# A change to a kernel

A Trainium2 kernel in Tile. Each change is traced through the code before it is run; then its result is given, and at the end why.

## The inputs

From the reference program:

~~~python
D_MODEL = 2048
BATCH = 1
SEQ = 256
DEPTH = 1
DEC_BATCH = 1
DEC_SEQ = 32
PAST_LEN = 512
CHUNK = 64
D_POOL = 1024
POOL_WINDOWS = (2, 4, 8, 16)
N_POOL_GROUPS = 4
POOL_GROUP = D_POOL // N_POOL_GROUPS
POOL_HIST = max(POOL_WINDOWS) - 1
D_SSD = 2048
SSD_HEAD_DIM = 64
SSD_HEADS = D_SSD // SSD_HEAD_DIM
SSD_GROUPS = 2
HEADS_PER_GROUP = SSD_HEADS // SSD_GROUPS
D_STATE = 128
SSD_CONV = 4
CONV_DIM = D_SSD + 2 * SSD_GROUPS * D_STATE
D_MIX = D_POOL + D_SSD
D_IN_PROJ = D_POOL + D_SSD + CONV_DIM + SSD_HEADS
D_FF = 5632
FFN_CONV = 3
EPS = 1e-6
kernel_name = "pool_ssd_hybrid_streaming_step"
_drawn_inputs = setup_inputs
def setup_inputs(seed: int = 0) -> dict:
    key = jax.random.key(seed)
    ks = jax.random.split(key, 32)
    f32 = jnp.float32
    nrm = lambda k, shape, sc: jax.random.normal(k, shape, f32) * sc
    gain = lambda k, shape: 1.0 + 0.1 * jax.random.normal(k, shape, f32)
    dt0 = jnp.exp(jax.random.uniform(ks[10], (DEPTH, SSD_HEADS), f32, np.log(1e-3), np.log(1e-1)))
    return {
        "x_prompt": nrm(ks[0], (BATCH, SEQ, D_MODEL), 1.0),
        "x_sample": nrm(ks[1], (DEC_BATCH, DEC_SEQ, D_MODEL), 1.0),
        "cache_pool": nrm(ks[2], (DEPTH, DEC_BATCH, POOL_HIST, D_POOL), 1.0),
        "state_ssd_conv": nrm(ks[3], (DEPTH, DEC_BATCH, SSD_CONV - 1, CONV_DIM), 1.0),
        "state_ssd": nrm(ks[4], (DEPTH, DEC_BATCH, SSD_HEADS, SSD_HEAD_DIM, D_STATE), 0.1),
        "state_ffn_conv": nrm(ks[5], (DEPTH, DEC_BATCH, FFN_CONV - 1, 2 * D_FF), 1.0),
        "norm_mix_pre": gain(ks[6], (DEPTH, D_MODEL)),
        "w_in": nrm(ks[7], (DEPTH, D_MODEL, D_IN_PROJ), D_MODEL ** -0.5),
        "w_pool": nrm(ks[8], (DEPTH, N_POOL_GROUPS, POOL_GROUP, POOL_GROUP), POOL_GROUP ** -0.5),
        "pool_scale": gain(ks[9], (DEPTH, D_POOL)),
        "ssd_conv_w": nrm(ks[11], (DEPTH, SSD_CONV, CONV_DIM), SSD_CONV ** -0.5),
        "ssd_conv_b": nrm(ks[12], (DEPTH, CONV_DIM), 0.02),
        "ssd_dt_bias": dt0 + jnp.log(-jnp.expm1(-dt0)),
        "ssd_a_log": jnp.log(jax.random.uniform(ks[13], (DEPTH, SSD_HEADS), f32, 1.0, 16.0)),
        "ssd_d": gain(ks[14], (DEPTH, SSD_HEADS)),
        "ssd_norm": gain(ks[15], (DEPTH, D_SSD)),
        "w_out": nrm(ks[16], (DEPTH, D_MIX, D_MODEL), D_MIX ** -0.5),
        "norm_mix_post": gain(ks[17], (DEPTH, D_MODEL)),
        "norm_ffn_pre": gain(ks[18], (DEPTH, D_MODEL)),
        "w_up": nrm(ks[19], (DEPTH, D_MODEL, 2 * D_FF), D_MODEL ** -0.5),
        "ffn_conv_w": nrm(ks[20], (DEPTH, FFN_CONV, 2 * D_FF), FFN_CONV ** -0.5),
        "ffn_conv_b": nrm(ks[21], (DEPTH, 2 * D_FF), 0.02),
        "w_down": nrm(ks[22], (DEPTH, D_FF, D_MODEL), D_FF ** -0.5),
        "norm_ffn_post": gain(ks[23], (DEPTH, D_MODEL)),
    }
def setup_inputs(seed=0):
    import zlib
    import numpy as np
    out = dict(_drawn_inputs(seed))
    spreads = {}
    factors = {'ffn_conv_b': 3.462}
    for name, (base, spread) in spreads.items():
        noise = np.random.default_rng([zlib.crc32(name.encode()), seed]).standard_normal(out[name].shape)
        drawn = base * np.exp(spread * noise) if base else spread * noise
        out[name] = __import__('jax').numpy.asarray(drawn.astype(out[name].dtype))
    for name, factor in factors.items():
        out[name] = (out[name] * factor).astype(out[name].dtype)
    return out
~~~

## The kernel

This version passes the check below. Parts that the changes do not touch are left out, as marked.

~~~python
from contextlib import ExitStack
import concourse.bass as bass
import concourse.tile as tile
from concourse import mybir
from concourse._compat import with_exitstack
from concourse.masks import make_identity
F32 = mybir.dt.float32
F32R = mybir.dt.float32r
AF = mybir.ActivationFunctionType
ALU = mybir.AluOpType
AX = mybir.AxisListType
PSUM = bass.MemoryType.PSUM
DRAM = bass.MemoryType.DRAM
P = 128
TC = {"schedule_with_timeline_sim": True}
D_MODEL = 2048
NP_ = 256
NS = 32
NT = NP_ + NS
D_POOL = 1024
D_SSD = 2048
CONV = 2560
HEADS = 32
D_FF = 5632
EPS = 1e-6
KD = D_MODEL // P
NX = D_SSD // P
NF = D_FF // P
NXC = CONV // P
NU = D_POOL // P
BLK = ((0, P), (P, P), (NP_, NS))
WINDOWS = (2, 4, 8, 16)
HALF = NF // 2
MW = 416
EVAC = 100
SUMS_AFTER = 2
XS_RATE = (0, 0, 1, 0, 1, 0, 1, 0)
Z_RATE = (1, 0, 1, 1, 0, 1, 1, 0)
TAIL = NT - P
NB = 768
NW = NB + HEADS
CHUNKS = ((0, 1), (1, 1), (2, 1), (3, 1), (4, 1), (5, 1), (6, 2), (8, 2), (10, 2), (12, 2), (14, 2))
BUSY = 11
TURNED = 6
PIECES = ((6, 4), (10, 6))
# ... lines 46 to 83 left out
):
    nc = tc.nc
    act, dve, pool, pe, sp = nc.scalar, nc.vector, nc.gpsimd, nc.tensor, nc.sync
    def rows(ap):
        return ap.rearrange("o (t p) -> (o t) p", p=P)
    def rows3(ap):
        return ap.rearrange("o r (t p) -> (o r t) p", p=P)
    def rows4(ap):
        return ap.rearrange("o b r (t p) -> (o b r t) p", p=P)
    const = ctx.enter_context(tc.tile_pool(name="const", bufs=1))
    wpool = ctx.enter_context(tc.tile_pool(name="wpool", bufs=4))
    apool = ctx.enter_context(tc.tile_pool(name="apool", bufs=16))
    bpool = ctx.enter_context(tc.tile_pool(name="bpool", bufs=20))
    acc_ps = ctx.enter_context(tc.tile_pool(name="acc_ps", bufs=5, space=PSUM))
    aux_ps = ctx.enter_context(tc.tile_pool(name="aux_ps", bufs=3, space=PSUM))
    dram = ctx.enter_context(tc.tile_pool(name="dram", bufs=1, space=DRAM))
    def aux(shape, name):
        return aux_ps.tile(shape, F32, tag="aux", name=name)
    def atile(name):
        return apool.tile([P, 2, NT], F32R, tag="a", name=name)
    def btile(name):
        return bpool.tile([P, NT], F32, tag="b", name=name)
    def split_from(a, src, scale=None):
        if scale is None:
            act.activation(a[:, 0, :], src, AF.Copy)
            dve.tensor_tensor(a[:, 1, :], src, a[:, 0, :].bitcast(F32), op=ALU.subtract)
        else:
            return (
                act.activation(a[:, 0, :], src, AF.Copy, scale=scale),
                dve.scalar_tensor_tensor(
                    a[:, 1, :], src, scale, a[:, 0, :].bitcast(F32), op0=ALU.mult, op1=ALU.subtract
                ),
            )
    ahead = [0]
    pin = tc.keep_in_program_order
    def fetch_w(view, kb, nk, c0, nc_):
        raw = wpool.tile([P, nk, nc_], F32, tag="raw", name="raw")
        with tc.high_priority(offset=ahead[0]):
            if view is win:
                for k0, k1, src in ((0, TURNED, win0),) + tuple((k, k + n, w) for (k, n), w in zip(PIECES, view)):
                    a, b = max(k0, kb), min(k1, kb + nk)
                    if a < b:
                        sp.dma_start(out=raw[:, a - kb : b - kb, :], in_=src[:, a - k0 : b - k0, c0 : c0 + nc_])
            else:
                sp.dma_start(out=raw, in_=view[:, kb : kb + nk, c0 : c0 + nc_])
        return raw
    def split_w(raw, kb, nk, nc_, after=()):
        out = []
        step = min(nk, 1024 // nc_)
        for k in range(0, nk, step):
            n = min(step, nk - k)
            hi = wpool.tile([P, n, nc_], F32R, tag="hi", name="whi")
            lo = wpool.tile([P, n, nc_], F32R, tag="lo", name="wlo")
# ... lines 137 to 143 left out
        return out
    def mm3(out, wh, wl, a, start, stop, then=lambda ins: ins):
        then(pe.matmul(out, wh, a[:, 0, :], start=start, stop=False))
        then(pe.matmul(out, wh, a[:, 1, :], start=False, stop=False))
        then(pe.matmul(out, wl, a[:, 0, :], start=False, stop=stop))
    def project(view, groups, acts, ksplit, before=None, done=None, spare=(), hold=(), behind=None, wait=()):
        n_all = sum(-(-w // P) for _, w in groups)
        accs = [acc_ps.tile([P, NT], F32, tag="acc", name="acc") for m in range(n_all - len(spare))]
        accs.extend(spare)
        k_first, k_last = ksplit[0][0], ksplit[-1][0] + ksplit[-1][1] - 1
        after = before(*ksplit[0]) if before else None
# ... lines 155 to 175 left out
    def blocks_out(d, t, src, pool_):
        s = pool_.tile([P, NT], F32, tag="blocks", bufs=1, name="blocks")
        dve.transpose(s, src)
        dv = d[:, t * P : (t + 1) * P].rearrange("(j r) (i f) -> i r j f", r=32, f=32)
        for i in range(4):
            sp.dma_start(out=dv[i], in_=s[32 * i : 32 * (i + 1), :].rearrange("r (j f) -> r j f", f=32))
    K16 = [(0, 8), (8, 8)]
    ones = const.tile([P, P], F32, name="ones")
    pool.memset(ones, 1.0)
    upool = ExitStack()
    up_ = upool.enter_context(tc.tile_pool(name="upool", bufs=1))
    start = ExitStack()
    xin = start.enter_context(tc.tile_pool(name="xin", bufs=1))
    busy = xin.tile([P, NT], F32R, name="busy")
    for o, n in BLK:
        pin(dve.tensor_copy(busy[:, o : o + n], ones[:, 0:n]))
    ident = const.tile([P, P], F32, name="ident")
    make_identity(nc, ident)
    x0 = [wpool.tile([P, TURNED * P], F32, tag="hi", name="x0") for b in range(2)]
    x0s = wpool.tile([NS, TURNED * P], F32, tag="lo", name="x0s")
    xt = xin.tile([P, 9, NS * (KD - TURNED)], F32, name="xt")
    win = [w_in[0, k * P : (k + n) * P, :].rearrange("(p j) w -> p j w", p=P) for k, n in PIECES]
    win0 = w_in[0, 0 : TURNED * P, :].rearrange("(k p) w -> p k w", p=P)
    O_Z, O_X = D_POOL, D_POOL + D_SSD
    O_B, O_DT = O_X + D_SSD, O_X + CONV
    raws = []
    def first_input(queue, b, c):
        pin(queue.dma_start(out=x0[b][:, c], in_=x_prompt[0, b * P : (b + 1) * P, c]))
    def columns_of(c):
        k, n = PIECES[c]
        return slice(NS * (k - TURNED), NS * (k - TURNED + n))
    def input_load(c):
        k, n = PIECES[c]
        f = slice(k * P, (k + n) * P)
        for i in range(4):
            pool.dma_start(
                out=xt[NS * i : NS * (i + 1), 0:8, columns_of(c)],
                in_=x_prompt[0, :, f].rearrange("(b t) (i w) -> i t b w", t=NS, i=4)[i],
            )
        for i in range(4):
            pool.dma_start(
                out=xt[NS * i : NS * (i + 1), 8, columns_of(c)], in_=x_sample[0, :, f].rearrange("t (i w) -> i t w", i=4)[i]
            )
    def piece(kb):
        c = int(kb >= PIECES[1][0])
        return c, kb - PIECES[c][0]
    def first_load(kb, n):
        raw = wpool.tile([P, n, NW], F32, tag="raw", name="raw")
        if kb < TURNED:
            src = win0[:, kb : kb + n]
        else:
            c, j = piece(kb)
            src = win[c][:, j : j + n]
        pin(sp.dma_start(out=raw[:, :, 2 * P :], in_=src[:, :, O_B : O_B + NW - 2 * P]))
        pin(sp.dma_start(out=raw[:, :, : 2 * P], in_=src[:, :, D_POOL - 2 * P : D_POOL]))
        raws.append(raw)
    g_mix_pre = const.tile([P, KD], F32, name="g0")
    g_in = xin.tile([TURNED, P], F32, name="g_in")
    pin(act.dma_start(out=g_in, in_=norm_mix_pre[0, 0 : TURNED * P].rearrange("(k p) -> k p", p=P)))
    for b in range(2):
        first_input(sp, b, slice(0, 2 * P))
    pin(act.dma_start(out=x0s, in_=x_sample[0, :, 0 : TURNED * P]))
# ... lines 238 to 243 left out
    tri = const.tile([P, P], F32, name="tri")
# ... lines 245 to 247 left out
    eps_t = const.tile([P, 1], F32, name="eps_t")
    pool.memset(eps_t, EPS)
    warm = const.tile([P, 1], F32, name="warm")
    pin(act.activation(warm, eps_t, AF.Copy))
    rec = const.tile([P, 16], F32, name="rec")
    for t in range(16):
        pool.memset(rec[:, t : t + 1], 1.0 / (t + 1))
    scan_one = const.tile([HEADS, NT], F32, name="scan_one")
# ... lines 256 to 258 left out
    sel = const.tile([HEADS, 2], F32, name="sel")
    pick = const.tile([HEADS, NX], F32, name="pick")
# ... lines 261 to 263 left out
    sel64 = const.tile([HEADS, 2, 64], F32, name="sel64")
    dve.tensor_copy(sel64, sel.unsqueeze(2).broadcast_to([HEADS, 2, 64]))
    NE = 4
    ebuf = []
    for i in range(NE):
        e = const.tile([P, 326], F32, name=f"ebuf{i}")
# ... lines 270 to 276 left out
    for i in range(4):
        e = up_.tile([P, 350], F32, name=f"ubuf{i}")
        pool.memset(e, 0.0)
        ubuf.append(e)
    pb_in = xin.tile([108, P], F32, name="pb_in")
# ... lines 282 to 285 left out
    pa_in = xin.tile([124, P], F32, name="pa_in")
# ... lines 287 to 292 left out
    pc_in = xin.tile([120, P], F32, name="pc_in")
    pool.dma_start(out=pc_in, in_=rows4(cache_pool))
    pf_in = xin.tile([NF * 2, 6, P], F32, name="pf_in")
# ... lines 296 to 300 left out
    hp = const.tile([HEADS, 3], F32, name="hp")
    for i, v in enumerate((ssd_dt_bias, ssd_a_log, ssd_d)):
        pool.dma_start(out=hp[:, i : i + 1], in_=v.rearrange("o h -> h o"))
    def columns(src, n, name, copy=None):
        o = const.tile([P, n], F32, name=name)
        p_ = aux([P, n], "pt")
        pin(pe.transpose(p_, src, ident[:n, :n]))
        if copy is None:
            pin(dve.tensor_copy(o, p_))
        else:
            copy.append((o, p_))
        return o
    xn = []
    xT = []
    xT_d = dram.tile([D_MODEL, NT], F32, name="xT_d")
    first = [aux([P, NT], "acc_x") for _ in range(2)]
    first += [acc_ps.tile([P, NT], F32, tag="acc", name="acc") for _ in range(5)]
    def keep_busy(n):
        for _ in range(n):
            pin(pe.matmul(first[1], busy[:, 0:P], busy, start=True, stop=True))
# ... lines 321 to 323 left out
    ssum = xin.tile([P, 12], F32, name="ssum")
    junk = wpool.tile([P, TURNED * P], F32, tag="lo", name="junk")
    sel4 = xin.tile([P, NS], F32, name="sel4")
    dve.tensor_reduce(sel4, ident.rearrange("p (i t) -> p t i", i=4), axis=AX.X, op=ALU.add)
    spots = xin.tile([P, 9, NS], F32, name="spots")
    pf = const.tile([P, 6, NF * 2], F32, name="pf")
# ... lines 330 to 332 left out
    def turn_first(t):
        p_ = aux([P, NT], "pt")
        for b in range(2):
            pin(pe.transpose(p_[:, b * P : (b + 1) * P], x0[b][:, t * P : (t + 1) * P], ident))
            keep_busy(0 if t else 2)
        pin(pe.transpose(p_[:, NP_:], x0s[:, t * P : (t + 1) * P], ident[:NS, :NS]))
        return p_
    def prepare(i, p_=None):
        kb, n = CHUNKS[i]
        raw = raws.pop(0)
        w = xin.tile([P, n, 2 * NW + HEADS], F32R, tag="w", bufs=3, name="w")
        hi, lo = w[:, :, :NW], w[:, :, NW : 2 * NW]
        tiles = range(kb, kb + n)
# ... lines 346 to 389 left out
    SQUARES = {7: range(3), 8: range(3, 6), 9: range(6, 9)}
    early = ExitStack()
    early.enter_context(tc.high_priority(offset=2000))
    p_ = turn_first(0)
    keep_busy(3)
    ahead_w = [prepare(0, p_)]
    for i, (kb, n) in enumerate(CHUNKS):
        if TURNED <= i + 1 < len(CHUNKS):
            ahead_w.append(prepare(i + 1))
        if i == len(CHUNKS) - 1:
# ... lines 400 to 412 left out
            rstd = const.tile([P, NT], F32, tag="spread", bufs=3, name="rstd")
# ... lines 414 to 450 left out
    pah = const.tile([P, 100], F32, name="pah")
    act.activation(pah, pa[:, 0:100], AF.Copy, scale=0.5)
    p_scale = pa[:, 100:108]
    g_ssd = const.tile([P, NX], F32, name="g_ssd")
# ... lines 455 to 457 left out
    mp = mixer.enter_context(tc.tile_pool(name="mixer", bufs=1))
    sc_stage = const.tile([P, 2, 3, NXC], F32, name="sc_stage")
    np_stage = const.tile([P, 2, 15, NU], F32, name="np_stage")
# ... lines 461 to 465 left out
    def conv_in(i, p_):
        e = ebuf[n_conv[0] % NE]
        n_conv[0] += 1
        with tc.high_priority(offset=EVAC):
            dve.tensor_tensor(e[:, 3:259], p_[:, :NP_], rstd[:, :NP_], op=ALU.mult)
            dve.tensor_tensor(e[:, 262:294], p_[:, NP_:], rstd[:, NP_:], op=ALU.mult)
        pool.tensor_copy(e[:, 259:262], hist_c[:, :, i])
        return e
    def conv_out(i, e, out):
# ... lines 475 to 477 left out
        c = mp.tile([P, 291], F32, tag="conv", bufs=2, name="conv")
# ... lines 479 to 483 left out
        th = mp.tile([P, 291], F32, tag="tanh", bufs=2, name="tanh")
# ... lines 485 to 489 left out
    def pool_in(i, p_):
        u = u_of[i] = ubuf[n_u[0] % 4]
        n_u[0] += 1
        with tc.high_priority(offset=EVAC):
            dve.tensor_tensor(u[:, 15:271], p_[:, :NP_], rstd[:, :NP_], op=ALU.mult)
            dve.tensor_tensor(u[:, 286:318], p_[:, NP_:], rstd[:, NP_:], op=ALU.mult)
        pool.tensor_copy(u[:, 271:286], hist_u[:, :, i])
# ... lines 497 to 511 left out
    v = mp.tile([HEADS, NT], F32, tag="z", bufs=4, name="v")
    v_lo = mp.tile([HEADS, NT], F32, tag="sq", bufs=2, name="v_lo")
# ... lines 514 to 518 left out
    for i in range(2):
        pool_in(NU - 2 + i, first[i])
    xs_ps = [project(win, [(O_X, 256)], xn, K16, wait=last_split)]
    for t in range(KD):
        if t < TURNED:
# ... lines 524 to 528 left out
        pin(sp.dma_start(out=to, in_=xT[t]))
    xs_in = {}
    def htile(name, n=NT, tag=None):
        return mp.tile([HEADS, n], F32, tag=tag or name, name=name, bufs={"z": 4}.get(tag, 2) if tag else 1)
# ... lines 533 to 556 left out
    g = mp.tile([HEADS, 4, MW], F32, tag="m", bufs=2, name="g")[:, 0, :]
# ... lines 558 to 566 left out
    g_d = dram.tile([HEADS, MW], F32, name="g_d")
    sp.dma_start(out=g_d, in_=g)
# ... lines 569 to 572 left out
    tok = mp.tile([P, 3, 2, HEADS], F32, name="tok")
    tokd = const.tile([P, 3, HEADS], F32, name="tokd")
    for b, (o, go) in enumerate(((0, 0), (P, 256), (TAIL, MW - P))):
        p_ = aux([P, 3, HEADS], "ptok")
# ... lines 577 to 586 left out
    p_ = aux([P, 2 * NX], "phv")
    pe.matmul(p_, sel64.rearrange("h r q -> h (r q)"), hv, start=True, stop=True)
    dcol = const.tile([P, 2 * NX], F32, name="dcol")
# ... lines 590 to 595 left out
    b_d = dram.tile([NT, 2 * P], F32, name="b_d")
    cbt = mp.tile([P, 2, MW], F32, name="cbt")
    pool.memset(cbt, 0.0)
    for gi in range(2):
        blocks_out(b_d, gi, bc[gi], mp)
        p_ = aux([P, MW], "pcb")
# ... lines 602 to 609 left out
    h0v = state_ssd.rearrange("o b (t r) q n -> (r q) (o b t) n", r=2)
    hpv = new_ssd_p.rearrange("o b (t r) q n -> (r q) (o b t) n", r=2)
    hsv = new_ssd_s.rearrange("o b (t r) q n -> (r q) (o b t) n", r=2)
    xs = []
    ready = []
    def ssd_first(q):
        gb = mp.tile([P, 4, MW], F32, tag="gb", bufs=2, name="gb")
        pool.dma_start(out=gb, in_=g_d[4 * q : 4 * q + 4, :].unsqueeze(0).broadcast_to([P, 4, MW]))
        h0 = mp.tile([P, 2 * P], F32, tag="h0", bufs=2, name="h0")
# ... lines 619 to 623 left out
        h0t = mp.tile([P, 2, P], F32, tag="h0t", bufs=2, name="h0t")
        dve.transpose(h0t.rearrange("p i c -> p (i c)"), h0)
        ce = mp.tile([P, 4, NS], F32, tag="ce", bufs=2, name="ce")
        act.activation(ce, gb[:, :, 384:], AF.Exp)
        cs = bc[2 + q // 4][:, NP_:]
        dve.tensor_tensor(ce, ce, cs.unsqueeze(1).broadcast_to([P, 4, NS]), op=ALU.mult)
        ready.append((gb, h0t, ce))
    tokens = {}
    def ssd_tokens(q):
        xk = mp.tile([P, 3, 2 * P], F32, tag="xk", bufs=2, name="xk")
        c = slice(2 * q * P, (2 * q + 2) * P)
        pool.dma_start(out=xk[:, 0:2, :], in_=xs_d[:NP_, c].rearrange("(b p) c -> p b c", p=P))
        pool.dma_start(out=xk[:, 2, :], in_=xs_d[TAIL:, c])
        tokens[q] = xk
    def ssd_quad(q):
        gi = q // 4
# ... lines 640 to 643 left out
        xw = mp.tile([P, 3, 2 * P], F32, tag="xw", bufs=2, name="xw")
# ... lines 645 to 648 left out
        m = mp.tile([P, 4, MW], F32, tag="m", bufs=2, name="m")
# ... lines 650 to 678 left out
        for i in range(2):
            t = 2 * q + i
            dve.scalar_tensor_tensor(xs[t], xs[t], dcol[:, t : t + 1], ys[i], op0=ALU.mult, op1=ALU.add)
    def token_sums(p_, sq, first_, last_, pin=False):
        for b, o in enumerate((0, P, NT - P)):
            ins = pe.matmul(
                p_[:, b : b + 1], sq[:, o : o + P], ones[:, 0:1],
                start=first_ and b == 0, stop=last_ and b == 2, skip_group_check=True,
            )
            if pin:
                tc.keep_in_program_order(ins)
    def token_rstd(p_, scale, name):
        o = const.tile([P, 3], F32, tag="trs", bufs=2, name=name)
        act.activation(o, p_[:, 0:3], AF.Sqrt, bias=eps_t, scale=scale)
        dve.reciprocal(o, o)
        return o
    sums_at = []
    def spread(rs, name, pin=False, out=None):
        p_ = aux([P, NT], name) if out is None else out
        for b, (o, n) in enumerate(BLK):
            ins = pe.matmul(
                p_[:, o : o + n], rs[:, b : b + 1].broadcast_to([P, P]), ident[:, P - n :], start=True, stop=True
            )
            if pin:
                tc.keep_in_program_order(ins)
        return p_
    def rstd_all(sq, scale, name, pin=False):
        p_ = aux([P, NT], "psum_t")
        ins = pe.matmul(p_, ones, sq, start=True, stop=True)
        if pin:
            tc.keep_in_program_order(ins)
            sums_at.append(ins)
        with tc.high_priority(offset=800 if pin else 0):
            o = const.tile([P, NT], F32, tag="spread", bufs=3, name=name)
            act.activation(o, p_, AF.Sqrt, bias=eps_t, scale=scale)
            dve.reciprocal(o, o)
        return o
    def copy_out(p_, pool_, name):
        o = pool_.tile([P, NT], F32, tag="spread", bufs=3, name=name)
        act.activation(o, p_, AF.Copy)
        return o
    def sq_add(accum, src, pool_, first_):
        if first_:
            act.activation(accum, src, AF.Square)
        else:
            q = pool_.tile([P, NT], F32, tag="sq", bufs=2, name="sq")
            act.activation(q, src, AF.Square)
            pool.tensor_tensor(accum, accum, q, op=ALU.add)
    gsum = [mp.tile([P, NT], F32, tag="gsum", bufs=2, name="gsum") for _ in range(2)]
    zs = {}
    def gate_in(t, p_):
        z = mp.tile([P, NT], F32, tag="z", bufs=4, name="z")
        with tc.high_priority(offset=EVAC):
            dve.tensor_tensor(z, p_, rstd, op=ALU.mult)
        zs[t] = z
    def gate_silu(t):
        th = mp.tile([P, NT], F32, tag="tanh", bufs=2, name="tanh_z")
        act.activation(th, zs[t], AF.Tanh, scale=0.5)
        dve.scalar_tensor_tensor(zs[t], th, 1.0, zs[t], op0=ALU.add, op1=ALU.mult)
    def gate_mul(t):
        dve.tensor_tensor(xs[t], xs[t], zs[t], op=ALU.mult)
        sq_add(gsum[t // 8], xs[t], mp, t % 8 == 0)
    def xs_evac(i, ps):
        for j in range(2):
            xs_in[2 * i + j] = conv_in(2 * i + j, ps[j])
    def xs_conv(i):
        for j in range(2):
            o = btile("xs")
            conv_out(2 * i + j, xs_in[2 * i + j], o)
            blocks_out(xs_d, 2 * i + j, o, mp)
            xs.append(o)
    xs_d = dram.tile([NT, D_SSD], F32, name="xs_d")
    xs_evac(0, xs_ps[0])
    quads = list(range(NX // 2))
    gates = list(range(NX))
    done = [-1]
    rg = []
    def run_quads(n):
        for _ in range(n):
            if quads and 2 * quads[0] + 1 < len(xs):
                done[0] = 2 * quads[0] + 1
                ssd_quad(quads.pop(0))
    def run_gates():
        while gates and gates[0] in zs and gates[0] <= done[0]:
            gate_mul(gates.pop(0))
    for i in range(1, NX // 2):
        if XS_RATE[i]:
            ssd_tokens(quads[0])
        ps = project(win, [(O_X + 256 * i, 256)], xn, K16)
        xs_evac(i, ps)
        xs_conv(i - 1)
        run_quads(XS_RATE[i])
    for i in range(NX // 2):
        if Z_RATE[i]:
            ssd_tokens(quads[0])
        ps = project(win, [(O_Z + 256 * i, 256)], xn, K16)
        for j in range(2):
            gate_in(2 * i + j, ps[j])
        if i == 0:
            xs_conv(NX // 2 - 1)
        if i == 5:
            rg.append(rstd_all(gsum[0], 0.25 / 1024, "rg0"))
# ... lines 781 to 785 left out
        if i > 5:
            for t in range(4 * i - 24, 4 * i - 20):
                dve.tensor_tensor(xs[t], xs[t], rg[0], op=ALU.mult)
    run_quads(NX)
    run_gates()
    for i in (NU - 2, NU - 1):
        rows_ = mp.tile([P, 4, MW], F32, tag="m", bufs=2, name="win_m")
        u, cur = u_of[i], pool_window(i, (rows_[:, j, :318] for j in range(4)))
        for c in (slice(15, 271), slice(286, 318)):
            dve.scalar_tensor_tensor(
                u[:, c], cur[:, c], 1.0 / WINDOWS[i // 2], u[:, c], op0=ALU.mult, op1=ALU.subtract
            )
    assert not gates and not quads
    def state_out(stage, n, outs, pool_):
        for s in range(2):
            p_ = aux([n, P], "pso")
            pe.transpose(p_, stage[:, s, :], ident)
            o = pool_.tile([P, P], F32, tag="so", bufs=2, name="so")
            act.activation(o[:n, :], p_, AF.Copy)
            sp.dma_start(out=outs[s], in_=o[:n, :])
    ups = [project(win, [(512, 256)], xn, K16)]
    rg.append(rstd_all(gsum[1], 0.25 / 1024, "rg1"))
    mixer.close()
    outp = ExitStack()
    op_ = outp.enter_context(tc.tile_pool(name="outp", bufs=1))
    uin = {}
    mix = [None] * (NU + NX)
    def pool_tile(i):
        u = u_of[i]
        cur = pool_window(i, (op_.tile([P, 318], F32, tag="win", bufs=3, name="win") for _ in range(4)))
        w = WINDOWS[i // 2]
        d = op_.tile([P, NT], F32, tag="dpool", bufs=2, name="dpool")
        dve.scalar_tensor_tensor(d[:, :NP_], cur[:, 15:271], 1.0 / w, u[:, 15:271], op0=ALU.mult, op1=ALU.subtract)
        dve.scalar_tensor_tensor(d[:, NP_:], cur[:, 286:318], 1.0 / w, u[:, 286:318], op0=ALU.mult, op1=ALU.subtract)
        a = op_.tile([P, 2, NT], F32R, tag="du", bufs=4, name="du")
        split_from(a, d)
        uin[i] = a
    def pool_parts(i):
        a = op_.tile([P, 2, NT], F32R, tag="du", bufs=4, name="du")
        for o, n, c in ((0, NP_, 15), (NP_, NS, 286)):
            src = u_of[i][:, c : c + n]
            act.activation(a[:, 0, o : o + n], src, AF.Copy)
            dve.tensor_tensor(a[:, 1, o : o + n], src, a[:, 0, o : o + n].bitcast(F32), op=ALU.subtract)
        uin[i] = a
    wpv = w_pool.rearrange("o g (k p) c -> p (o g k) c", p=P)
    def pool_group(i):
        raw = fetch_w(wpv, 2 * i, 2, 0, 256)
        wq = split_w(raw, 0, 2, 256)[0]
        for j in range(2):
            o = aux([P, NT], "acc_x") if j else acc_ps.tile([P, NT], F32, tag="acc", name="acc")
            c = slice(j * P, (j + 1) * P)
            for k, hi, lo in wq:
                mm3(o, hi[:, c], lo[:, c], uin[2 * i + k], k == 0, k == 1)
            a = op_.tile([P, 2, NT], F32R, name=f"mixp{2 * i + j}")
            split_from(a, o, p_scale[:, 2 * i + j : 2 * i + j + 1])
            mix[2 * i + j] = a
    for n, i in enumerate((2, 1, 0)):
        ps = ups.pop() if n == 0 else project(win, [(256 * i, 256)], xn, K16)
        for j in range(2):
            pool_in(2 * i + j, ps[j])
        if n:
            pool_group(i + 2)
        for t in range(2 * i + 2, 2 * i + 4):
            if n:
                pool_tile(t)
            else:
                pool_parts(t)
        for t in range(8 + 3 * n, min(11 + 3 * n, NX)):
            tc.keep_in_program_order(dve.tensor_tensor(xs[t], xs[t], rg[1], op=ALU.mult))
    for t in range(NX):
        a = atile("mixs")
        split_from(a, xs[t], g_ssd[:, t : t + 1])
        mix[NU + t] = a
# ... lines 859 to 862 left out
    xT = op_.tile([P, KD, NT], F32, name="xT2")
    x1 = []
    msum = op_.tile([P, NT], F32, name="msum")
    p_m = aux([P, NT], "psum_m")
    tc.keep_in_program_order(act.activation(warm, eps_t, AF.Sqrt))
    last_sq = []
    def mix_out(p_):
        m = len(x1)
        o = btile("mg")
        if m < KD - 2:
            sq_add(msum, p_, op_, m == 0)
        else:
            q = op_.tile([P, NT], F32, name=f"msq{m}")
            with tc.high_priority(offset=400):
                act.activation(q, p_, AF.Square)
            last_sq.append(q)
        if m == KD - 1:
            for i, q in enumerate(last_sq):
                if i:
                    state_mm(LATE, *late_in[0], pin=True)
                tc.keep_in_program_order(pe.matmul(p_m, ones, q, start=False, stop=i == 1))
        act.activation(o, p_, AF.Copy, scale=g_mix_post[:, m : m + 1])
        x1.append(o)
    btok = op_.tile([P, 2, 3, P], F32, name="btok")
    for gi in range(2):
        c = slice(gi * P, (gi + 1) * P)
        sp.dma_start(out=btok[:, gi, 0:2, :], in_=b_d[:NP_, c].rearrange("(b p) c -> p b c", p=P))
        pool.memset(btok[: P - NS, gi, 2, :], 0.0)
        sp.dma_start(out=btok[P - NS :, gi, 2, :], in_=b_d[NP_:, c])
    def state_in(t, spare=False, ahead_=False):
        if spare:
            xw, a = btile("xw_p"), btile("xw_s")
            xp, xq, h = xw[:, : 2 * P], a[:, :P], a[:, P : 2 * P]
        else:
            a = atile("xw_a") if ahead_ else op_.tile([P, 2, NT], F32R, tag="du", bufs=4, name="xw")
            a = a.rearrange("p r c -> p (r c)").bitcast(F32)
            xp, xq, h = a[:, : 2 * P], a[:, 2 * P : 3 * P], a[:, 3 * P : 4 * P]
        c = slice(t * P, (t + 1) * P)
        w = tokd[:, :, 2 * t : 2 * t + 2]
        pool.dma_start(out=xp.rearrange("p (b c) -> p b c", b=2), in_=xs_d[:NP_, c].rearrange("(b p) c -> p b c", p=P))
        pool.dma_start(out=xq, in_=xs_d[TAIL:, c])
        pool.dma_start(out=h, in_=h0v[:, t, :])
        for x_, w_, n in ((xp, w[:, 0:2, :], 2), (xq, w[:, 2:3, :], 1)) if spare else ((a[:, : 3 * P], w, 3),):
            o = x_.rearrange("p (b r q) -> p b r q", b=n, r=2)
            dve.tensor_tensor(o, o, w_.unsqueeze(3).broadcast_to([P, n, 2, 64]), op=ALU.mult)
        dve.tensor_scalar(h, h, dcol[:, NX + t : NX + t + 1], None, op0=ALU.mult)
        return xp, xq, h
    def state_mm(t, xp, xq, h, pin=False):
        gi = t // 8
        st = acc_ps.tile([P, 2, P], F32, tag="acc", name="pst")
        for o, x_, b in ((0, xp[:, :P], 0), (0, xp[:, P:], 1), (1, xq, 2)):
            ins = pe.matmul(st[:, o, :], x_, btok[:, gi, b, :], start=b != 1, stop=b != 0)
            if pin:
                tc.keep_in_program_order(ins)
        ho = (
            op_.tile([P, 2 * NT], F32, tag=f"mixp{t - LATE}", bufs=1, name="ho")
            if pin else op_.tile([P, 318], F32, tag="win", bufs=3, name="ho")
        )[:, : 2 * P].rearrange("p (r c) -> p r c", r=2)
        act.activation(ho, st, AF.Copy)
        pool.tensor_tensor(ho[:, 1, :], ho[:, 1, :], h, op=ALU.add)
        sp.dma_start(out=hpv[:, t, :], in_=ho[:, 0, :])
        sp.dma_start(out=hsv[:, t, :], in_=ho[:, 1, :])
    LATE = NX - 8
    late_in = []
    def mix_before(g):
        def hook(kb, n):
            if g == 0 and kb == 0:
                pool_group(1)
                pool_group(0)
            if g == 7 and kb == 0:
                pe.matmul(p_m, ones, msum, start=True, stop=False)
        return hook
    for grp in ((0, 1), (2,), (3,), (4,), (5,), (6,), (7,)):
        project(
            wov, [(256 * c, 256) for c in grp], mix, [(8, 8), (16, 8), (0, 8)],
            mix_before(grp[0]), lambda m, p_: mix_out(p_),
        )
        if grp[0] < 6:
            for t in range(LATE * (grp[0] - 2) // 4, LATE * (grp[0] - 1) // 4) if grp[0] else ():
                state_mm(t, *state_in(t))
        elif grp[0] == 6:
            late_in[:] = [state_in(t, t >= LATE + 4) for t in range(LATE, NX - 2)]
        if grp[0] == 0:
            sp.dma_start(out=xT, in_=xT_d.rearrange("(k q) n -> q k n", q=P))
            state_out(sc_stage.rearrange("p s r t -> p s (r t)"), 60, (rows4(new_sconv_p), rows4(new_sconv_s)), op_)
        if grp[0] == 2:
            state_out(np_stage.rearrange("p s r t -> p s (r t)"), 120, (rows4(new_pool_p), rows4(new_pool_s)), op_)
    late_in += [state_in(t, ahead_=True) for t in range(NX - 2, NX)]
    rm = const.tile([P, NT], F32, tag="spread", bufs=3, name="rm")
    tc.keep_in_program_order(act.activation(rm, p_m, AF.Sqrt, bias=eps_t, scale=1.0 / D_MODEL))
    tc.keep_in_program_order(dve.reciprocal(rm, rm))
    for t in range(LATE + 1, NX):
        state_mm(t, *late_in[t - LATE], pin=True)
    up_acc = [aux([P, NT], "acc_x") for _ in range(2)]
    hn = []
    late = []
    xsum = op_.tile([P, NT], F32, name="xsum")
    squares = {}
    for s in range(KD + 2):
        if s < KD:
            tc.keep_in_program_order(dve.tensor_tensor(x1[s], x1[s], rm, op=ALU.mult))
            tc.keep_in_program_order(dve.tensor_tensor(x1[s], x1[s], xT[:, s, :], op=ALU.add))
        if 0 <= s - 1 < KD:
            t = s - 1
            a = atile("hn")
            hi = act.activation(a[:, 0, :], x1[t], AF.Copy, scale=g_ffn_pre[:, t : t + 1])
            lo = dve.scalar_tensor_tensor(
                a[:, 1, :], x1[t], g_ffn_pre[:, t : t + 1], a[:, 0, :].bitcast(F32),
                op0=ALU.mult, op1=ALU.subtract,
            )
            tc.keep_in_program_order(lo)
            if t == 0:
                late.extend((hi, lo))
            q = xsum if t == 0 else op_.tile([P, NT], F32, tag="sq", bufs=2, name="sq")
# ... lines 977 to 979 left out
        if 0 < s - 2:
            tc.keep_in_program_order(dve.tensor_tensor(xsum, xsum, squares.pop(s - 2), op=ALU.add))
    norm_2 = []
    x1d = dram.tile([NT, D_MODEL], F32, name="x1d")
# ... lines 984 to 986 left out
    fp = ffn.enter_context(tc.tile_pool(name="ffn", bufs=1))
    wuv = w_up.rearrange("o (k p) c -> p (o k) c", p=P)
    wdv = w_down.rearrange("o (k p) c -> p (o k) c", p=P)
    fc_stage = fp.tile([P, 2, 2, 2 * NF], F32, name="fc_stage")
    nconv = [0]
    def fconv(i, p_):
# ... lines 993 to 1002 left out
        c = fp.tile([P, 290], F32, tag="fc", bufs=6, name="fc")
        act.activation(c, e[:, 0:290], AF.Identity, bias=pf[:, 3, i : i + 1], scale=pf[:, 0, i : i + 1])
        for r_ in range(1, 3):
            dve.scalar_tensor_tensor(c, e[:, r_ : r_ + 290], pf[:, r_, i : i + 1], c, op0=ALU.mult, op1=ALU.add)
        return c
    f = []
    def finish_pair(cg, cv):
        act.activation(cg, cg, AF.Silu)
        fr = fp.tile([P, NT], F32, tag="fr", bufs=2, name="fr")
        dve.tensor_tensor(fr[:, :NP_], cg[:, :NP_], cv[:, :NP_], op=ALU.mult)
        dve.tensor_tensor(fr[:, NP_:], cg[:, 258:], cv[:, 258:], op=ALU.mult)
        a = fp.tile([P, 2, NT], F32R, tag="fa", bufs=23, name="fa")
        split_from(a, fr)
        f.append(a)
    conv_ = {}
    def up(tiles, spare=()):
        each = [(kind, j0 + i) for kind, j0, n in tiles for i in range(n)]
        waiting = []
        def out(m, p_):
            waiting.append((each[m], p_))
            if not norm_2 and m == SUMS_AFTER:
                norm_2.append(rstd_all(xsum, 1.0 / D_MODEL, "r2", pin=True))
            while norm_2 and waiting:
                (kind, j), p_ = waiting.pop(0)
                conv_[kind, j] = fconv(kind * NF + j, p_)
        project(
            wuv, [(kind * D_FF + j * P, n * P) for kind, j, n in tiles], hn,
            [(0, 4), (4, 4), (8, 4), (12, 4)] if spare else K16, done=out, spare=spare,
            hold=tuple(late) if spare else (), behind=sums_at if spare else None,
        )
    def up_half(lo_, hi_):
        for j in range(lo_, hi_, 2):
            if j == 0:
                up(((0, 0, 2), (1, 0, 2), (0, 2, 2), (1, 2, 1)), up_acc)
            else:
                if j != 2:
                    up(((0, j, 2),))
                up(((1, j, 2),) if j != 2 else ((1, 3, 1),))
                for t in range(j - 2, j) if j <= KD else ():
                    blocks_out(x1d, t, x1[t], fp)
            for q in range(j, j + 2):
                finish_pair(conv_.pop((0, q)), conv_.pop((1, q)))
    part = []
    up_half(0, HALF)
    for m in range(0, KD, 2):
        for p_ in project(wdv[:, 0:HALF, :], [(m * P, 256)], f[:HALF], [(0, 8), (8, 8), (16, 6)]):
            o = btile("part")
            act.activation(o, p_, AF.Copy)
            part.append(o)
    up_half(HALF, NF)
    for s, o_ in enumerate((new_fconv_p, new_fconv_s)):
        p_ = aux([2 * NF, 2, P], "pfo")
        for r_ in range(2):
            pe.transpose(p_[:, r_, :], fc_stage[:, s, r_, :], ident)
        so = fp.tile([2 * NF, 2, P], F32, tag="fso", bufs=1, name="fso")
        act.activation(so, p_, AF.Copy)
        sp.dma_start(out=o_.rearrange("o b r (t p) -> t (o b r) p", p=P), in_=so)
    f2 = f[HALF:]
    fsum = fp.tile([P, NT], F32, tag="fc", bufs=6, name="fsum")
    tc.keep_in_program_order(act.activation(warm, eps_t, AF.Sqrt))
    xr = []
    for q in range(4):
        for b in range(2):
            t = apool.tile([P, 512], F32, tag="a", name="xr")
            sp.dma_start(out=t, in_=x1d[b * P : (b + 1) * P, 512 * q : 512 * (q + 1)])
            xr.append(t)
    xr_s = apool.tile([P, 512], F32, tag="a", name="xr_s")
    for q in range(4):
        sp.dma_start(out=xr_s[NS * q : NS * (q + 1), :], in_=x1d[NP_:NT, 512 * q : 512 * (q + 1)])
    ft = [apool.tile([P, 512], F32, tag="a", name="ft") for _ in range(6)]
    ft_s = apool.tile([P, 512], F32, tag="a", name="ft_s")
    p_f0 = aux([P, 1], "psum_f0")
    p_f = aux([P, 2], "psum_f")
    fd = dram.tile([NT, D_MODEL], F32, name="fd")
    def to_tokens(t):
        blocks_out(fd, t, part[t], fp)
        q, n = t // 4, (t % 4 + 1) * P
        if t % 4 == 3 or t == KD - 3:
            c = slice(512 * q, 512 * q + n)
            for b in range(2):
                sp.dma_start(out=ft[2 * q + b][:, :n], in_=fd[b * P : (b + 1) * P, c])
            sp.dma_start(out=ft_s[NS * q : NS * (q + 1), :n], in_=fd[NP_:NT, c])
    def other_sums(sq, first_):
        pin(pe.matmul(p_f[:, 0:1], sq[:, P:NP_], ones[:, 0:1], start=first_, stop=False, skip_group_check=True))
        for q in range(4):
            pin(pe.matmul(
                p_f[NS * q : NS * q + NS, 1:2], sq[:, NP_:], ones[:, 0:1],
                start=False, stop=not first_ and q == 3, skip_group_check=True,
            ))
    def factors(src, bias, n, name):
        o = const.tile([P, 2], F32, tag="trs", bufs=2, name=name)[:, :n]
        pin(act.activation(o, src, AF.Sqrt, bias=bias, scale=1.0 / D_MODEL))
        pin(dve.reciprocal(o, o))
        return o
    def down_out(t, p_):
        dve.tensor_tensor(part[t], part[t], p_, op=ALU.add)
        sq_add(fsum, part[t], fp, t == 0)
        act.activation(part[t], part[t], AF.Copy, scale=g_ffn_post[:, t : t + 1])
    n_tok = [0]
    for m in range(0, KD - 2, 2):
        def hook(kb, n):
            if m and kb == 16:
                while n_tok[0] < m:
                    to_tokens(n_tok[0])
                    n_tok[0] += 1
# ... lines 1108 to 1111 left out
    A, B = KD - 2, KD - 1
# ... lines 1113 to 1116 left out
    for (kb, n), raw in zip(K22, raws):
        for k in range(0, n, 4):
            m = min(4, n - k)
            if len(parts) < 4:
                hi = wpool.tile([P, m, 256], F32R, tag="hi", name="whi")
                lo = wpool.tile([P, m, 256], F32R, tag="lo", name="wlo")
            else:
                rest = wpool.tile([P, 2, 4, 256], F32R, tag="raw", name="wlast")
# ... lines 1125 to 1128 left out
    late_ = wpool.tile([P, 6 * P], F32, tag="raw", name="late")
    ft.append(late_[:, : 4 * P])
    g_row = late_[:, 4 * P :]
    sp.dma_start(out=g_row, in_=norm_ffn_post[:, A * P :].broadcast_to([P, 2 * P]))
    ft.append(bpool.tile([P, NT], F32, tag="b", name="ft3"))
    p_1 = [acc_ps.tile([P, 2, NT - P], F32, tag="acc", name="acc") for t in (A, B)]
    p_0 = acc_ps.tile([P, 2 * P], F32, tag="acc", name="acc_t")
    last = acc_ps.tile([P, 4 * P], F32, tag="acc", name="pft")
    last_s = aux([P, 2 * P], "pft")
    def add_to(t, c, p_):
        return pin(dve.tensor_tensor(part[t][:, c], part[t][:, c], p_, op=ALU.add))
    def turn(t):
        c = slice((t - A) * P, (t - A + 1) * P)
        pin(pe.transpose(last[:, 2 * P + c.start : 2 * P + c.stop], part[t][:, P:NP_], ident))
        pin(pe.matmul(last_s[P - NS :, c], part[t][:, NP_:], ident, start=True, stop=True))
# ... lines 1144 to 1159 left out
    bias_0 = fp.tile([P, 1], F32, name="bias_0")
    pin(dve.tensor_scalar(bias_0, p_f0, 1.0 / D_MODEL, EPS, op0=ALU.mult, op1=ALU.add))
    pin(act.activation(last[:, : 2 * P], ft[7][:, : 2 * P], AF.Copy))
    sq = [fp.tile([P, NT], F32, tag="fr", bufs=2, name="fsq") for t in (A, B)]
# ... lines 1164 to 1182 left out
    def y_out(q, b, rf):
        x = xr[2 * q + b]
        f_ = last if (q, b) == (3, 1) else ft[2 * q + b]
        pin(dve.scalar_tensor_tensor(x, f_, rf, x, op0=ALU.mult, op1=ALU.add))
        pin(sp.dma_start(out=y_prompt[0][b * P : (b + 1) * P, 512 * q : 512 * (q + 1)], in_=x))
# ... lines 1188 to 1190 left out
    pin(sp.dma_start(out=y_sample[0].rearrange("s (q c) -> q s c", q=4), in_=xr_s))
    y_out(3, 1, rf[:, 0:1])
    sum_0 = fp.tile([P, 1], F32, name="sum_0")
    sq_0 = fp.tile([P, 290], F32, tag="fc", bufs=6, name="sq_0")
    pin(act.activation(sq_0[:, : 2 * P], p_0, AF.Square, accum_out=sum_0))
    pin(dve.tensor_tensor(ft[6][:, 2 * P :], p_0, g_row, op=ALU.mult))
    p_y = acc_ps.tile([P, 512], F32, tag="acc", name="py_")
    pin(pe.matmul(p_y, ident, xr[0], start=True, stop=False))
    rf = factors(sum_0, bias_0, 1, "rf0")
    diag = fp.tile([P, P], F32, tag="fc", bufs=6, name="diag")
    pin(act.activation(diag, ident, AF.Copy, scale=rf[:, 0:1]))
    pin(pe.matmul(p_y, diag, ft[0], start=False, stop=True))
# ... lines 1203 to 1205 left out
    pin(act.dma_start(out=y_prompt[0][0:P, 0:512], in_=xr[0]))
    y_out(3, 0, rf[:, 0:1])
    ffn.close()
_INS = [
# ... lines 1210 to 1214 left out
_OUTS = [
# ... lines 1216 to 1218 left out
def kernel(**inputs):
# ... lines 1220 to 1224 left out
    for name in _INS:
        a = _np.ascontiguousarray(inputs[name])
        arrays[f"in_{name}"] = a
        args.append(nc.dram_tensor(f"in_{name}", a.shape, mybir.dt.from_np(a.dtype), kind="ExternalInput").ap())
    for i, shape in enumerate(_OUTS):
        args.append(nc.dram_tensor(f"out_{i}", shape, F32, kind="ExternalOutput").ap())
# ... lines 1231 to 1235 left out
~~~

## The check

Each version is built for the chip and then run in the instruction-level simulator with its race detector on. The run must end, and the outputs must be finite and agree with the reference within bounds. A version can fail by a data race, a semaphore race, a deadlock, NaN or inf, wrong values, a read of memory that it has not written, or a refusal by the build. The simulator fills memory that was never written with NaN and refuses most reads of bytes that still belong to an earlier tile. Tile gives a tile its slot at its first write; tiles of one tag take their slots in the order in which the code first writes them, while other ready work may be reordered; a deadlock over slots is found when the kernel is built.

## Change 1, to the kernel above

~~~diff
--- before.py
+++ after.py
@@ -879,7 +879,7 @@
         if m == KD - 1:
             for i, q in enumerate(last_sq):
                 if i:
-                    state_mm(LATE, *late_in[0], pin=True)
+                    state_mm(LATE, *late_in[0])
                 tc.keep_in_program_order(pe.matmul(p_m, ones, q, start=False, stop=i == 1))
         act.activation(o, p_, AF.Copy, scale=g_mix_post[:, m : m + 1])
         x1.append(o)
@@ -887,37 +887,80 @@
     for gi in range(2):
         c = slice(gi * P, (gi + 1) * P)
         sp.dma_start(out=btok[:, gi, 0:2, :], in_=b_d[:NP_, c].rearrange("(b p) c -> p b c", p=P))
-        pool.memset(btok[: P - NS, gi, 2, :], 0.0)
-        sp.dma_start(out=btok[P - NS :, gi, 2, :], in_=b_d[NP_:, c])
-    def state_in(t, spare=False, ahead_=False):
-        if spare:
-            xw, a = btile("xw_p"), btile("xw_s")
-            xp, xq, h = xw[:, : 2 * P], a[:, :P], a[:, P : 2 * P]
+        if gi:
+            pool.memset(btok[: P - NS, gi, 2, :], 0.0)
+            sp.dma_start(out=btok[P - NS :, gi, 2, :], in_=b_d[NP_:, c])
         else:
-            a = atile("xw_a") if ahead_ else op_.tile([P, 2, NT], F32R, tag="du", bufs=4, name="xw")
-            a = a.rearrange("p r c -> p (r c)").bitcast(F32)
-            xp, xq, h = a[:, : 2 * P], a[:, 2 * P : 3 * P], a[:, 3 * P : 4 * P]
+            for j in range(4):
+                sp.dma_start(out=btok[NS * j : NS * (j + 1), gi, 2, :], in_=b_d[NP_:, c])
+    p_ = aux([P, HEADS], "pwq")
+    wq = op_.tile([P, 2, 2], F32, name="wq")
+    for j in range(4):
+        c = slice(NS * j, NS * (j + 1))
+        pe.matmul(p_[c, :], ident[:, P - NS :], tokd[:, 2, :], start=True, stop=True)
+        dve.tensor_copy(wq[c], p_[c, 0:16].rearrange("p (g j r) -> p j g r", g=2, j=4)[:, j])
+    def states_of(g):
+        def four(name):
+            t = op_.tile([P, 2, NT], F32R, tag="du", bufs=4, name=name)
+            return t.rearrange("p r c -> p (r c)").bitcast(F32)[:, : 4 * P]
+        c = slice(4 * g * P, (4 * g + 4) * P)
+        xp = [four("xw").rearrange("p (b c) -> p b c", b=2) for _ in range(2)]
+        h = four("h").rearrange("p (j n) -> p j n", j=4)
+        xq = op_.tile([P, 318], F32, tag="win", bufs=3, name="xq")[:, :P]
+        for i, x_ in enumerate(xp):
+            ci = slice(c.start + 2 * P * i, c.start + 2 * P * (i + 1))
+            pool.dma_start(out=x_, in_=xs_d[:NP_, ci].rearrange("(b p) c -> p b c", p=P))
+        for j in range(4):
+            pool.dma_start(
+                out=xq[NS * j : NS * (j + 1), :], in_=xs_d[NP_:, c.start + P * j : c.start + P * (j + 1)]
+            )
+        pool.dma_start(out=h, in_=h0v[:, 4 * g : 4 * g + 4, :])
+        for i, x_ in enumerate(xp):
+            w = tokd[:, 0:2, 8 * g + 4 * i : 8 * g + 4 * i + 4]
+            o = x_.rearrange("p b (r q) -> p b r q", r=4)
+            dve.tensor_tensor(o, o, w.unsqueeze(3).broadcast_to([P, 2, 4, 64]), op=ALU.mult)
+        o = xq.rearrange("p (r q) -> p r q", r=2)
+        dve.tensor_tensor(o, o, wq[:, g, :].unsqueeze(2).broadcast_to([P, 2, 64]), op=ALU.mult)
+        dve.tensor_tensor(
+            h, h, dcol[:, NX + 4 * g : NX + 4 * g + 4].unsqueeze(2).broadcast_to([P, 4, P]), op=ALU.mult
+        )
+        st = [acc_ps.tile([P, 2, P], F32, tag="acc", name="pst") for _ in range(2)]
+        st += [aux([P, 2, P], "pst") for _ in range(2)]
+        for j in range(4):
+            for b in range(2):
+                pin(pe.matmul(
+                    st[j][:, 0, :], xp[j // 2][:, b, P * (j % 2) : P * (j % 2 + 1)], btok[:, 0, b, :],
+                    start=b == 0, stop=b == 1,
+                ))
+        for j in range(4):
+            r_ = slice(NS * j, NS * (j + 1))
+            pin(pe.matmul(st[j][:, 1, :], xq[r_, :], btok[r_, 0, 2, :], start=True, stop=True))
+        ho = four("ho").rearrange("p (j n) -> p j n", j=4)
+        for j in range(4):
+            act.activation(ho[:, j], st[j][:, 0], AF.Copy)
+            dve.tensor_tensor(h[:, j], h[:, j], st[j][:, 1], op=ALU.add)
+        sp.dma_start(out=hpv[:, 4 * g : 4 * g + 4, :], in_=ho)
+        sp.dma_start(out=hsv[:, 4 * g : 4 * g + 4, :], in_=h)
+    def state_in(t, ahead_=False):
+        a = atile("xw_a") if ahead_ else op_.tile([P, 2, NT], F32R, tag="du", bufs=4, name="xw")
+        a = a.rearrange("p r c -> p (r c)").bitcast(F32)
+        xp, xq, h = a[:, : 2 * P], a[:, 2 * P : 3 * P], a[:, 3 * P : 4 * P]
         c = slice(t * P, (t + 1) * P)
         w = tokd[:, :, 2 * t : 2 * t + 2]
         pool.dma_start(out=xp.rearrange("p (b c) -> p b c", b=2), in_=xs_d[:NP_, c].rearrange("(b p) c -> p b c", p=P))
         pool.dma_start(out=xq, in_=xs_d[TAIL:, c])
         pool.dma_start(out=h, in_=h0v[:, t, :])
-        for x_, w_, n in ((xp, w[:, 0:2, :], 2), (xq, w[:, 2:3, :], 1)) if spare else ((a[:, : 3 * P], w, 3),):
-            o = x_.rearrange("p (b r q) -> p b r q", b=n, r=2)
-            dve.tensor_tensor(o, o, w_.unsqueeze(3).broadcast_to([P, n, 2, 64]), op=ALU.mult)
+        o = a[:, : 3 * P].rearrange("p (b r q) -> p b r q", b=3, r=2)
+        dve.tensor_tensor(o, o, w.unsqueeze(3).broadcast_to([P, 3, 2, 64]), op=ALU.mult)
         dve.tensor_scalar(h, h, dcol[:, NX + t : NX + t + 1], None, op0=ALU.mult)
         return xp, xq, h
-    def state_mm(t, xp, xq, h, pin=False):
+    def state_mm(t, xp, xq, h):
         gi = t // 8
         st = acc_ps.tile([P, 2, P], F32, tag="acc", name="pst")
         for o, x_, b in ((0, xp[:, :P], 0), (0, xp[:, P:], 1), (1, xq, 2)):
-            ins = pe.matmul(st[:, o, :], x_, btok[:, gi, b, :], start=b != 1, stop=b != 0)
-            if pin:
-                tc.keep_in_program_order(ins)
-        ho = (
-            op_.tile([P, 2 * NT], F32, tag=f"mixp{t - LATE}", bufs=1, name="ho")
-            if pin else op_.tile([P, 318], F32, tag="win", bufs=3, name="ho")
-        )[:, : 2 * P].rearrange("p (r c) -> p r c", r=2)
+            pin(pe.matmul(st[:, o, :], x_, btok[:, gi, b, :], start=b != 1, stop=b != 0))
+        ho = op_.tile([P, 2 * NT], F32, tag=f"mixp{t - LATE}", bufs=1, name="ho")
+        ho = ho[:, : 2 * P].rearrange("p (r c) -> p r c", r=2)
         act.activation(ho, st, AF.Copy)
         pool.tensor_tensor(ho[:, 1, :], ho[:, 1, :], h, op=ALU.add)
         sp.dma_start(out=hpv[:, t, :], in_=ho[:, 0, :])
@@ -937,9 +980,8 @@
             wov, [(256 * c, 256) for c in grp], mix, [(8, 8), (16, 8), (0, 8)],
             mix_before(grp[0]), lambda m, p_: mix_out(p_),
         )
-        if grp[0] < 6:
-            for t in range(LATE * (grp[0] - 2) // 4, LATE * (grp[0] - 1) // 4) if grp[0] else ():
-                state_mm(t, *state_in(t))
+        if grp[0] in (2, 4):
+            states_of(grp[0] // 2 - 1)
         elif grp[0] == 6:
             late_in[:] = [state_in(t, t >= LATE + 4) for t in range(LATE, NX - 2)]
         if grp[0] == 0:
@@ -952,7 +994,7 @@
     tc.keep_in_program_order(act.activation(rm, p_m, AF.Sqrt, bias=eps_t, scale=1.0 / D_MODEL))
     tc.keep_in_program_order(dve.reciprocal(rm, rm))
     for t in range(LATE + 1, NX):
-        state_mm(t, *late_in[t - LATE], pin=True)
+        state_mm(t, *late_in[t - LATE])
     up_acc = [aux([P, NT], "acc_x") for _ in range(2)]
     hn = []
     late = []
~~~

### Trace

1. The diff, hunk by hunk.
- Hunk 1: `state_mm(LATE, *late_in[0])` loses `pin=True`.
- Hunk 2a: `btok[:, 0, 2, :]` receives the 32 sample rows of `b_d` four times; group 1 keeps its memset.
- Hunk 2b: new `p_` (tag aux, [128, 32]) and `wq` [128, 2, 2].
- Hunk 2c: new `states_of(g)`: four "du" tiles, one "win" tile, two "acc" and two "aux" PSUM tiles.
- Hunk 2d: `state_in` goes from `(t, spare, ahead_)` to `(t, ahead_)`; `state_mm` always pins and uses tag `mixp{t - LATE}`.
- Hunk 3: `states_of(0)` after group 2, `states_of(1)` after group 4; the call `state_in(t, t >= LATE + 4)` is unchanged.
- Hunk 4: the late `state_mm` calls lose `pin=True`.

2. Hunks 1 and 4. The parameter `pin` is gone, so the name resolves to the outer `pin = tc.keep_in_program_order`. The remaining calls have t = 8..15, giving tags mixp0..mixp7 as before.

3. The unchanged call. Does the second positional argument still mean the same thing? `late_in[:] = [state_in(t, t >= LATE + 4) for t in range(LATE, NX - 2)]` runs t = 8..13 with LATE = 8. Before, True for t = 12, 13 set `spare` and took four `btile`s. Now it sets `ahead_`, so t = 12, 13 take `atile("xw_a")`: tag "a", `bufs=16`.

4. Occupancy of tag "a". `for t in range(NX): a = atile("mixs")` makes 16 tiles, `mix[8..23]`, which fill all 16 slots. Each `project(wov, ..., mix, [(8, 8), (16, 8), (0, 8)], ...)` takes `mix` as `acts`, so the matmuls of group 7 are the last readers. The xw_a tiles for t = 12, 13 can be written only once group 7's k = 8, 9 matmuls release two slots. The body of `project` is partly left out and is not guessed at; `ksplit` shows k = 8..15 first.

5. Is there a cycle through those two tiles?
- Writers of xw_a(12): three `pool.dma_start`, then `dve.tensor_tensor` and `dve.tensor_scalar`. None is pinned.
- Group 7's matmuls need `mix`, weight tiles (tags raw, hi, lo) and "acc" tiles. None is derived from xw_a, and the tag "a" tiles among them already hold their slots.
- Inside group 7, `mix_out` at m = 15 calls `state_mm(8, *late_in[0])`, which reads a "du" tile, not an "a" tile.
- The readers of xw_a(12), (13) are the pinned matmuls in `for t in range(LATE + 1, NX)`, after group 7 in the code.
- First-write order of tag "a": mixs 0..15, xw_a 12, 13, 14, 15, then hn. Each waits only on releases by group 7.

The slot is given at first write and other ready work may pass a waiting instruction, so group 7 proceeds and frees 16 slots. Four go to xw_a, twelve to hn 0..11. hn 12..15 wait for `state_mm(12..15)`, which precede them in the code and need only "acc" slots and mixp4..7, released after group 7's k = 0..7. The chain ends without a loop.

6. `wq`. `ident[:, 96:]` is [128, 32] and `tokd[:, 2, :]` is [128, 32], so out[m, h] = tokd[96 + m, 2, h]. Block 2 starts at TAIL = 160, so partition 96 + m is token 256 + m, a sample token. The product contracts over all 128 partitions. Are rows 0..95 finite? The old `state_in` multiplied them into `xq` on all 128 partitions and fed a matmul against zeroed `btok` rows, where NaN would have reached `new_ssd_s`. They are therefore finite, and 0 times finite is 0.
Outputs start at partitions 0, 32, 64, 96. The Trainium skill, "TensorE: Matmul & The Clock Gate", states that the output's start partition is the column tile. Each `start=True` matmul writes its own quadrant once and nothing accumulates. The copy reads column 8g + 2j + r: for j = 3, g = 1 that is heads 14, 15, which belong to tile t = 4g + j = 7 (heads 2t, 2t + 1). All 128 partitions of `wq` are written before `states_of(0)` reads them. VectorE reading PSUM is legal.

7. Prompt path in `states_of`. `four` gives 576 floats cut to 512.
- g = 0, i = 0: columns 0..255, heads 0..3. g = 1, i = 1: columns 768..1023, heads 12..15, that is `8 + 4 : 8 + 8`.
- `xp[j // 2][:, b, P * (j % 2) : ...]`: j = 3 takes i = 1, second half, tile 4g + 3.
- `btok[:, 0, b, :]` is right since t = 0..7 gives `gi = t // 8 = 0`.
- `start=b == 0, stop=b == 1` closes the group in `st[j][:, 0, :]` before the sample matmul clears that bank's bits. The data stays and is only read afterwards.

8. Sample path. `xq[32j : 32j + 32]` receives `xs_d[256:288]`, columns of tile 4g + j, and is scaled by `wq[:, g, :]` per 64 columns. `xq[r_]` and `btok[r_, 0, 2, :]` both start at partition 32j, and the hunk 2a DMAs write all four quadrants of `btok[:, 0, 2, :]`. The contraction over 32 sample tokens equals the old 128-row one with 96 zero rows. `h` is scaled by `dcol[:, NX + 4g + j]`, matching `dcol[:, NX + t]`. `h[:, j] + st[j][:, 1]` has one PSUM input, on VectorE. Tiles 0..7 are all stored.

9. Bank conflicts among row tiles. The Trainium skill, "PSUM — Partial Sum Buffer", warns that different row tiles may not write one bank at once. The four K = 32 matmuls write `st[0..3]`, four live tiles, each padded to its own bank. The full-array matmul into `st[3][:, 0, :]` is issued four matmuls before the row-tile write into `st[3][:, 1, :]`; the one adjacent to it, j = 0, targets `st[0]`. A full-array matmul occupies every row group, and matmuls start and complete in program order. ScalarE's read of `st[j][:, 0]` and VectorE's read of `st[j][:, 1]` share a bank within one tile, a pair that Tile serializes.

10. Slots.
- "du", 4 slots: xp0, xp1, h, ho take at most 4. Earlier "du" tiles (`uin`) are released by `pool_group(1)` and `pool_group(0)` in group 0. `h` of `states_of(1)` can wait for a store of `states_of(0)`, and two of the tiles of `state_in(8..11)` for those of `states_of(1)`.
- "aux", 3 slots: `p_m` gets its slot only at group 7's hook. `pwq` is released after four copies. Two `pst` tiles fit, and the `pso` tiles rotate through the rest.
- "acc", 5 slots: two `pst` beside two accumulators per group.
- "win": one tile at a time.
- SBUF growth is `wq` alone.

11. Weighing. The leftover positional argument changed meaning, but it moves t = 12, 13 to tiles that wait on group 7 without group 7 waiting on them, and values are unchanged. If a fault does appear, a slot deadlock at build over tag "a" or "du" ranks first, followed by a bank conflict among the row-tiled matmuls. The riskiest new access is the write of xw_a(12) into a full tag, closed by `for t in range(LATE + 1, NX): state_mm(t, *late_in[t - LATE])` standing after group 7. The forecast is a pass.

Verdict before the run: it passes the check (chance of passing: 62 in 100).

### Result

The version passed the check. It also gave the right result on a Trainium2 chip.

## Why change 1 passed

A near version failed with a data race:

~~~text
PsumBankConflict: PSUM bank conflict (core 0): PE WRITE(pst_s_5038) and the earlier PE WRITE(pst_s_5038) both use PSUM bank 7, partitions 0-31, and nothing orders them: the earlier instruction is PE instruction #2835 and engine PE is only synchronized with PE instructions through #2730. PSUM collision: two Tensor Engine matmuls from different row tiles (stationary operands at SBUF partitions 0 and 32, tiling mode 32x128) write the same PSUM bank quadrant (partitions 0-127 and 0-127) without ordering. The PE array runs different row tiles of one tiling mode concurrently; on trn2 this is NRT error 1004 (PSUM_COLLISION) at 4 or more fp32 columns per matmul and silently wrong sums at 1-2 columns [cut]
~~~

From that version to this one:

~~~diff
--- before.py
+++ after.py
@@ -925,17 +925,19 @@
             h, h, dcol[:, NX + 4 * g : NX + 4 * g + 4].unsqueeze(2).broadcast_to([P, 4, P]), op=ALU.mult
         )
-        st, st_s = acc_ps.tile([P, 4, P], F32, tag="acc", name="pst"), aux([P, 4, P], "pst_s")
+        st = [acc_ps.tile([P, 2, P], F32, tag="acc", name="pst") for _ in range(2)]
+        st += [aux([P, 2, P], "pst") for _ in range(2)]
         for j in range(4):
             for b in range(2):
-                pe.matmul(
-                    st[:, j, :], xp[j // 2][:, b, P * (j % 2) : P * (j % 2 + 1)], btok[:, 0, b, :],
+                pin(pe.matmul(
+                    st[j][:, 0, :], xp[j // 2][:, b, P * (j % 2) : P * (j % 2 + 1)], btok[:, 0, b, :],
                     start=b == 0, stop=b == 1,
-                )
+                ))
         for j in range(4):
             r_ = slice(NS * j, NS * (j + 1))
-            pe.matmul(st_s[:, j, :], xq[r_, :], btok[r_, 0, 2, :], start=True, stop=True)
+            pin(pe.matmul(st[j][:, 1, :], xq[r_, :], btok[r_, 0, 2, :], start=True, stop=True))
         ho = four("ho").rearrange("p (j n) -> p j n", j=4)
-        act.activation(ho, st, AF.Copy)
-        dve.tensor_tensor(h, h, st_s, op=ALU.add)
+        for j in range(4):
+            act.activation(ho[:, j], st[j][:, 0], AF.Copy)
+            dve.tensor_tensor(h[:, j], h[:, j], st[j][:, 1], op=ALU.add)
         sp.dma_start(out=hpv[:, 4 * g : 4 * g + 4, :], in_=ho)
         sp.dma_start(out=hsv[:, 4 * g : 4 * g + 4, :], in_=h)
~~~

The riskiest place is the sample loop of `states_of`. `xq[r_, :]` and `btok[r_, 0, 2, :]` start at partitions 0, 32, 64 and 96, so these four K = 32 matmuls are four row tiles, each writing all 128 output partitions.

The deciding rule is in the Trainium skill, "PSUM — Partial Sum Buffer": different row tiles must not write one bank at once, and software must keep them apart. The message agrees with it.

The near version wrote all four into `aux([P, 4, P], "pst_s")`, which is 4 × 128 = 512 fp32, one 2 KiB bank. The message names `pst_s`, bank 7 and stationary operands at partitions 0 and 32, that is j = 0 and j = 1. Disjoint columns `st_s[:, j, :]` do not help. At 128 columns per matmul, both sources give error 1004 on trn2; no chip run of that version is shown.

This version builds `st` as four tiles, two "acc" and two `aux([P, 2, P], "pst")`. All are live together and each is padded to a bank, so `st[j][:, 1, :]` gives each row tile its own bank.

The added `pin` fixes issue order, and row tiles still run concurrently; `pin` alone with `st_s` was not run. `state_mm` contracts over all 128 partitions and has no row tiles.

The trace in hindsight. Step 9 decided it: four live `st` tiles, one bank per row tile. Step 11 ranked this below a slot deadlock over tag "a" or "du"; the near version failed here.

False steps:
- Step 5, "The readers of xw_a(12), (13) are the pinned matmuls": `pool.tensor_tensor(ho[:, 1, :], ho[:, 1, :], h, ...)` also reads them, likewise after group 7.
- Step 5, "Each waits only on releases by group 7": hn 12..15 wait for the slots of the four xw_a tiles, which the late `state_mm` calls release, as the next paragraph of that step says.
- Step 10, "two accumulators per group": group `(0, 1)` has four; the groups around `states_of` have two.

Steps 4 and 5 rested on left-out parts of `project`, step 6 on the left-out writes of `tokd`. The passing build settles the "a" and "du" slot doubts. The correct outputs settle the `wq` indices.

To carry over. When a change splits a 128-row contraction into matmuls whose operands start at partitions 0, 32, 64 and 96, check that each writes a PSUM tile of its own. Different columns of one bank do not separate row tiles.
